# A change to a kernel

A Trainium2 kernel in Tile. Each change is traced through the code before it is run; then its result is given, and at the end why.

## The inputs

From the reference program:

~~~python
D_MODEL = 1024
BATCH = 1
SEQ = 128
DEPTH = 1
DEC_BATCH = 1
DEC_SEQ = 1024
PAST_LEN = 128
GRID_W = 64
D_RNN = 1024
RG_BLOCKS = 16
RG_BW = D_RNN // RG_BLOCKS
CONV_W = 4
RG_C = 8.0
ML_HEADS = 4
ML_DIM = 1024
ML_HD = ML_DIM // ML_HEADS
CHUNK = 64
D_FF = 4 * D_MODEL
ALPHA = (2 * DEPTH) ** 0.25
BETA = (8 * DEPTH) ** -0.25
LN_EPS = 1e-5
IN_SIZES = [D_RNN, D_RNN, ML_DIM, ML_DIM, ML_DIM, ML_DIM, 2 * D_MODEL, 2 * ML_HEADS, 2 * ML_HEADS]
D_IN = sum(IN_SIZES)
kernel_name = "bidir_rglru_mlstm_prefix_diffusion_step"
~~~

The reference program's inputs, by name, type and shape:

~~~text
x_prompt: float32 [1, 128, 1024]
x_sample: float32 [1, 1024, 1024]
state_rglru_h: float32 [1, 1, 2, 1024]
state_mlstm_C: float32 [1, 1, 2, 4, 256, 256]
state_mlstm_n: float32 [1, 1, 2, 4, 256]
state_mlstm_m: float32 [1, 1, 2, 4]
c: float32 [1, 1024]
c_ctx: float32 [1024]
w_ada: float32 [1, 1024, 6144]
b_ada: float32 [1, 6144]
w_in: float32 [1, 1024, 8208]
rg_conv_w: float32 [1, 4, 1024]
rg_conv_b: float32 [1, 1024]
rg_wa: float32 [1, 2, 16, 64, 64]
rg_ba: float32 [1, 2, 1024]
rg_wx: float32 [1, 2, 16, 64, 64]
rg_bx: float32 [1, 2, 1024]
rg_lambda: float32 [1, 2, 1024]
w_rg_proj: float32 [1, 1024, 1024]
ml_b_igate: float32 [1, 2, 4]
ml_b_fgate: float32 [1, 2, 4]
ml_gn_g: float32 [1, 1024]
w_ml_proj: float32 [1, 1024, 1024]
b_merge: float32 [1, 2048]
w_out: float32 [1, 1024, 1024]
ln_g: float32 [1, 2, 1024]
ln_b: float32 [1, 2, 1024]
w_fc: float32 [1, 1024, 4096]
b_fc: float32 [1, 4096]
w_proj: float32 [1, 4096, 1024]
b_proj: float32 [1, 1024]
~~~

## The kernel

This version passes the check below. Parts that the changes do not touch are left out, as marked.

~~~python
import numpy as np
import concourse.bass as bass
import concourse.tile as tile
from concourse import mybir
from contextlib import ExitStack
from concourse.masks import make_identity
F = mybir.dt.float32
R = mybir.dt.float32r
AF = mybir.ActivationFunctionType
OP = mybir.AluOpType
PSUM = bass.MemoryType.PSUM
DRAM = bass.MemoryType.DRAM
D = 1024
KT = 8
T = 1152
NT = 9
C = 384
NC = 3
HEADS = 4
HD = 256
VW = 258
ALPHA = 2.0 ** 0.25
EPS = 1e-5
NEG = -1.0e30
PK = {}
_n = 0
for _k, _w in (("c", 16), ("conv_w", 32), ("conv_b", 8), ("ba", 16), ("bx", 16), ("lam", 16), ("gn", 8),
               ("bm", 16), ("bfc", 32), ("bada", 32), ("gb", 1), ("m0", 1), ("h0", 16)):
    PK[_k] = _n
# ... lines 30 to 35 stand in the diff
    def pool(self, st, name, bufs=1, space=None, **k):
        if space is None:
            return st.enter_context(self.tc.tile_pool(name=name, bufs=bufs, reuse_waits="tile", **k))
        if space == PSUM:
            return st.enter_context(self.tc.tile_pool(name=name, bufs=bufs, space=space, reuse_waits="tile", **k))
        return st.enter_context(self.tc.tile_pool(name=name, bufs=bufs, space=space, **k))
    def pk(self, name, i=0, n=1, p0=0, p1=128):
        o = PK[name] + i
        return self.pack[p0:p1, o:o + n]
# ... lines 45 to 51 stand in the diff
        self.nc.scalar.activation(hi, x, AF.Copy)
        (eng or self.nc.vector).tensor_tensor(lo, x, hi.bitcast(F), OP.subtract)
    def w_prep(self, j):
        while self.ns <= j and self.ns < len(self.seq):
            self.w_dma(self.ns)
            w = self.ring.tile([128, 2, 1024], R, name="w", tag="w", bufs=4)
            s = self.stg.pop(self.ns)
            self.split(w[:, 0], w[:, 1], s, self.nc.gpsimd if self.lo_pool else None)
# ... lines 60 to 67 stand in the diff
    def tick(self, n=1):
        for _ in range(n):
            for g in list(self.sides):
                if next(g, True):
                    self.sides.remove(g)
    def drain(self, g):
        while g in self.sides:
            if next(g, True):
                self.sides.remove(g)
    def pj(self):
        return self.ps.tile([128, 512], F, name="pj", tag="pj", bufs=self.npj)
    def xb(self):
        return self.ps.tile([128, 512], F, name="xb", tag="xb", bufs=self.nxb)
    def mm3(self, out, ah, al, bh, bl, first, last, stat_b=False):
# ... lines 82 to 84 left out
        mm(out, lhsT=al, rhs=bh, start=False, stop=last)
    def group(self, w, c):
        ps = self.pj()
        for k in range(KT):
            s = slice(k * 128, k * 128 + 128)
            self.mm3(ps[:, :C], w[:, 0, s], w[:, 1, s], self.hi[c][:, k, :], self.lo[c][:, k, :], k == 0, k == KT - 1)
        return ps[:, :C]
    def hilo(self, c):
        h = self.actv.tile([128, KT, C], R, name="hi", tag=f"hi{c}")
        l = self.actv.tile([128, KT, C], R, name="lo", tag=f"lo{c}")
        return h, l
    def rstd(self, out, var):
        self.nc.scalar.activation(out, var, AF.Sqrt, bias=self.eps)
        self.nc.vector.reciprocal(out, out)
    def ln_stats(self, x):
        nc = self.nc
        st = self.small.tile([128, 2, 6], F, name="st", tag="st", bufs=3)
        mv = self.small.tile([128, 4], F, name="mv", tag="mv", bufs=4)
        for i in range(2):
            nc.vector.bn_stats(st[:, i, :], x[:, i * 512:(i + 1) * 512])
        nc.vector.bn_aggr(mv[:, 0:2], st)
        self.rstd(mv[:, 2:3], mv[:, 1:2])
        nc.vector.scalar_tensor_tensor(mv[:, 3:4], mv[:, 0:1], -1.0, mv[:, 2:3], OP.mult, OP.mult)
        return mv
    def normalise(self, out, x, mv):
# ... lines 110 to 128 stand in the diff
        seq += fc(15) + pr(14) + pr(15)
        self.seq, self.nd, self.ns, self.nu, self.stg, self.blk = seq, 0, 0, 0, {}, {}
        self.lo_pool = False
        with ExitStack() as st:
            st.enter_context(tc.manual_schedule())
            self.dram = self.pool(st, "dram", space=DRAM)
            self.gm_d = [self.dram.tile([128, T], F, name=f"gm{i}") for i in range(16)]
            self.hml_d = [self.dram.tile([128, T], F, name=f"hml{i}") for i in range(8)]
            self.a_d = self.dram.tile([36, T], F, name="a_d")
            self.wi_d = self.dram.tile([36, T], F, name="wi_d")
            self.mod_d = [[self.dram.tile([1, 1024], F, name=f"mod{i}{j}") for j in range(2)] for i in range(4)]
            self.x2_d = [self.dram.tile([128, D], F, name=f"x2{i}") for i in range(NT)]
# ... lines 141 to 149 left out
            with ExitStack() as s1:
                hrp = self.pool(s1, "hr")
                self.HR = [hrp.tile([128, 2, T], F, name=f"hr{i}", tag=f"hr{i}") for i in range(4)]
# ... lines 153 to 176 left out
    def startup(self, st):
        nc, I = self.nc, self.I
        p = self.pool(st, "start")
        self.ps = self.pool(st, "ps0", space=PSUM)
        xs, was = [], []
# ... lines 182 to 206 left out
        tp = self.ps.tile([128, 16, 2], F, name="tp", tag="tp")
# ... lines 208 to 214 left out
        self.hi, self.lo = [], []
# ... lines 216 to 226 left out
    def to_cols(self, x, dst, off, t):
        nc = self.nc
        mv = self.ln_stats(x)
        self.normalise(x, x, mv)
        for g in range(2):
            tp = self.ps.tile([128, 4, 128], F, name="tpx", tag="tpx", bufs=3)
            for i in range(4):
                nc.tensor.transpose(tp[:, i, :], x[:, (4 * g + i) * 128:(4 * g + i + 1) * 128], self.ident)
            o = dst[:, 4 * g:4 * g + 4, off:off + 128]
            if g == 0:
                nc.scalar.activation(o, tp, AF.Copy)
            else:
                nc.vector.tensor_copy(o, tp)
    def gate_rows(self, p):
        nc, O = self.nc, self.O
        row = lambda n: p.tile([128, T], F, name=n, tag=n)
# ... lines 243 to 245 left out
        for t in (R1, R2):
            nc.gpsimd.memset(t, 0.0)
        MP = p.tile([36, NT], F, name="MP", tag="MP")
        nc.gpsimd.memset(MP, 0.0)
        nc.gpsimd.memset(MR[0:36], 1.0)
# ... lines 251 to 257 stand in the diff
        yield
        f = slice(64, 100)
        nc.scalar.activation(A[f], G[f], AF.Abs)
        nc.scalar.activation(A[f], A[f], AF.Exp, scale=-1.0)
        nc.scalar.activation(A[f], A[f], AF.Ln, bias=self.ones[f, 0:1])
        nc.vector.scalar_tensor_tensor(LF[0:36], G[f], 0.0, A[f], OP.min, OP.subtract)
        yield
        scan = nc.vector.tensor_tensor_scan
        b = slice(32, 36)
        scan(Fr[0:4], MR[0:4], LF[0:4], 0.0, OP.mult, OP.add)
        yield
        scan(Fr[b][:, ::-1], MR[b][:, ::-1], LF[b][:, ::-1], 0.0, OP.mult, OP.add)
        yield
        scan(M[0:4, 0:128], LF[0:4, 0:128], G[0:4, 0:128], 0.0, OP.add, OP.max)
        scan(M[0:4, 128:T], LF[0:4, 128:T], G[0:4, 128:T], self.pk("m0", 0, 1, 0, 4), OP.add, OP.max)
        yield
        r = lambda x, lo, hi: x[b, lo:hi][:, ::-1]
        scan(r(M, 0, 128), r(LF, 0, 128), r(G, 0, 128), 0.0, OP.add, OP.max)
        scan(r(M, 128, T), r(LF, 128, T), r(G, 128, T), self.pk("m0", 0, 1, 32, 36), OP.add, OP.max)
        yield
# ... lines 278 to 299 left out
        for i, X in enumerate((R1, R2)):
            for t0 in range(0, NT, 4):
                n = min(4, NT - t0)
                tp = self.xb()
# ... lines 304 to 308 left out
    def ada_rest(self, p):
        nc, I = self.nc, self.I
        for i in range(8):
            acc = [p.tile([128, 512], F, name="aacc", tag=f"aacc{j}") for j in range(2)]
# ... lines 313 to 321 left out
            br = p.tile([1, 512], F, name="br", tag="br")
# ... lines 323 to 331 left out
    def heads(self, st):
        nc, I = self.nc, self.I
        self.npj, self.nxb = 3, 5
        self.ps = self.pool(st, "ps1", space=PSUM)
        pa = self.pool(st, "headsA")
        self.pa = pa
        ada = self.ada_rest(pa)
        self.col = pa.tile([128, NT, 2, 16], F, name="col")
        sg = ExitStack()
        gp = self.pool(sg, "grow")
        gates = self.gate_rows(gp)
        self.sides.append(gates)
        next(gates)
        self.st2, self.pb = st, None
        self.o_next = None
        for h in range(HEADS):
            kT = pa.tile([128, 2, T], F, name="kT", tag="ko", bufs=2)
            qT = pa.tile([128, 2, T], F, name="qT", tag="qT")
            V = pa.tile([128, NT, VW], F, name="V", tag="V")
            Kt = pa.tile([128, NT, HD], F, name="Kt", tag="Kt")
# ... lines 352 to 364 stand in the diff
                for k in range(KT):
                    w = (w0 if k < 4 else w1).rearrange("p a (k n) -> p a k n", n=HD)
                    self.mm3(ps[:, :HD], self.hi[c][:, k, o:o + 128], self.lo[c][:, k, o:o + 128],
                             w[:, 0, k % 4], w[:, 1, k % 4], k == 0, k == KT - 1)
                nc.scalar.activation(V[:, t, 0:HD], ps[:, :HD], AF.Copy)
                if t % 2 == 0:
                    n = min(2, NT - t)
                    tp = self.xb()
                    for a in range(n):
                        for d in range(2):
                            nc.tensor.transpose(tp[:, (2 * a + d) * 128:(2 * a + d + 1) * 128],
                                                kT[:, d, (t + a) * 128:(t + a + 1) * 128], self.ident)
                    nc.scalar.activation(Kt[:, t:t + n].rearrange("p a e -> p (a e)"), tp[:, :n * HD], AF.Copy)
                self.tick()
            if h == 0:
                self.drain(gates)
                sg.close()
                self.pb = self.pool(st, "headsB")
                self.sides.append(ada)
            pb = self.pb
            E = [pb.tile([128, NT, 128], F, name="E", tag=f"E{d}") for d in range(2)]
            Cst = [pb.tile([128, 2, VW], F, name="Cst", tag=f"C{d}") for d in range(2)]
            for d in range(2):
                r = 32 * d + h
                nc.sync.dma_start(E[d].rearrange("p n t -> p (n t)"), self.a_d[r:r + 1, :].to_broadcast([128, T]))
# ... lines 390 to 396 stand in the diff
                    e = E[(3 * d + c) % 2]
                    for t in range(((3 * d + c) // 2) * 3, ((3 * d + c) // 2) * 3 + 3):
                        nc.vector.scalar_tensor_tensor(e[:, t, :], e[:, t, :], self.col[:, t, 0, 4 * ((3 * d + c) % 2) + h:4 * ((3 * d + c) % 2) + h + 1],
                                                       self.mask[(3 * d + c) % 2], OP.add, OP.min)
                    self.tick()
            for d in range(2):
                nc.scalar.activation(E[d].rearrange("p n t -> p (n t)"), E[d].rearrange("p n t -> p (n t)"), AF.Exp)
            fill = self.filler(h)
            for t0 in range(0, NT, 4):
                n = min(4, NT - t0)
                ps = self.xb()
                for t in range(t0, t0 + n):
                    s = slice(t * 128, (t + 1) * 128)
                    for d in range(2):
                        nc.tensor.matmul(ps[:, (t - t0) * 128:(t - t0 + 1) * 128], lhsT=kT[:, d, s], rhs=qT[:, d, s],
                                         start=(d == 0), stop=(d == 1))
                for d in range(2):
                    e = E[d][:, t0:t0 + n].rearrange("p n t -> p (n t)")
# ... lines 415 to 445 stand in the diff
        self.H = H
        self.hst = self.small.tile([128, NT, 6], F, name="hst", tag="hst", bufs=2)
        order = [[0] + list(range(1, NT)), [0] + list(range(NT - 1, 0, -1))]
        steps = [(d, order[d][s]) for s in range(NT) for d in range(2)]
        seen = set()
        wps = {}
        def load_wi(i):
            if i < len(steps) and steps[i][1] > 0:
                d, t = steps[i]
                wp = pb.tile([128, 128], F, name="wp", tag="wp", bufs=5)
# ... lines 456 to 458 left out
        def pre(i):
# ... lines 460 to 463 left out
            if t > 0:
                qs = pb.tile([128, 2, 128], F, name="qs", tag="qs", bufs=3)
# ... lines 466 to 475 left out
        for i, (d, t) in enumerate(steps):
# ... lines 477 to 494 left out
            if t in seen:
                nc.vector.scalar_tensor_tensor(H[:, t, :], num[:, :HD], den, H[:, t, :], OP.mult, OP.add)
                nc.vector.bn_stats(self.hst[:, t, :], H[:, t, :])
            else:
                seen.add(t)
                nc.scalar.activation(H[:, t, :], num[:, :HD], AF.Copy, scale=den)
            if kw is not None:
                if t == 0:
                    cc = pb.tile([128, 2, VW], F, name="cc", tag="cc")
                    for k in range(2):
                        nc.scalar.activation(cc[:, k, :], up[k][:, :VW], AF.Copy)
                    nc.scalar.dma_start(O["C"][d, h].rearrange("(k p) e -> p k e", p=128), cc[:, :, 0:HD])
                    nc.scalar.dma_start(O["n"][d, h].rearrange("(k p) -> p k", p=128), cc[:, :, HD], allow_slow_non_contiguous=True)
                else:
                    o = 127 if d == 0 else 0
                    for k in range(2):
# ... lines 511 to 517 stand in the diff
        H, hst, oT = self.H, self.hst, self.oT
        mv = self.small.tile([128, NT, 2], F, name="hmv", tag="hmv")
        rs = self.small.tile([128, NT], F, name="hrs", tag="hrs")
        for t in range(NT):
            nc.vector.bn_aggr(mv[:, t, :], hst[:, t, :])
        self.rstd(rs, mv[:, :, 1])
        for d in range(2):
            nc.scalar.activation(oT[:, d, :], oT[:, d, :], AF.Sigmoid)
        yield
        for t in range(NT):
            hn = pb.tile([128, HD], F, name="hn", tag="hn", bufs=2)
            nc.vector.tensor_scalar(hn, H[:, t, :], mv[:, t, 0:1], rs[:, t:t + 1], OP.subtract, OP.mult)
            tp = self.xb()
            for d in range(2):
                nc.tensor.transpose(tp[:, d * 128:(d + 1) * 128], hn[:, d * 128:(d + 1) * 128], self.ident)
            for d in range(2):
                o = oT[:, d, t * 128:(t + 1) * 128]
                nc.vector.scalar_tensor_tensor(o, tp[:, d * 128:(d + 1) * 128], self.pk("gn", 2 * h + d), o, OP.mult, OP.mult)
            yield
        yield
        for d in range(2):
            nc.sync.dma_start(self.hml_d[2 * h + d], oT[:, d, :])
    def rg(self, st):
        nc, I, O = self.nc, self.I, self.O
        self.npj, self.nxb = 2, 0
        self.ps = self.pool(st, "ps2", space=PSUM)
        p = self.pool(st, "rg")
# ... lines 545 to 549 left out
        lam = self.pk("lam", 0, 16)
        s, s2, q, e = (sm[:, i, :] for i in range(4))
        nc.scalar.activation(e, lam, AF.Abs)
        nc.scalar.activation(e, e, AF.Exp, scale=-1.0)
        nc.vector.tensor_scalar(s, e, 2.0, None, op0=OP.add)
# ... lines 555 to 558 left out
        for n in (17, 15, 13, 11, 9, 7, 5, 3):
            nc.vector.scalar_tensor_tensor(q, q, 1.0 / n, s2, OP.add, OP.mult)
        nc.vector.scalar_tensor_tensor(q, q, 1.0, s, OP.add, OP.mult)
        nc.vector.tensor_scalar(q, q, 2.0, None, op0=OP.mult)
        nc.vector.scalar_tensor_tensor(q, lam, 0.0, q, OP.min, OP.subtract)
# ... lines 564 to 575 stand in the diff
                    nc.scalar.activation(XP[:, 2:130], ps[:, 0:128], AF.Copy)
                    nc.scalar.activation(lat(XP)[:, 0:4, 2:66], ps[:, 128:384].rearrange("p (r w) -> p r w", w=64), AF.Copy)
                else:
                    r0 = 6 * c - 2
                    nc.scalar.activation(lat(XP)[:, r0:r0 + 6, 2:66], ps.rearrange("p (r w) -> p r w", w=64), AF.Copy)
                self.tick()
            xc = p.tile([128, XW + 1], F, name="xc", tag="xc", bufs=1)
            cw = lambda k: self.pk("conv_w", k * 8 + d)
            nc.vector.tensor_scalar(xc[:, :NF], flat(0, NF), cw(0), self.pk("conv_b", d), OP.mult, OP.add)
            nc.vector.scalar_tensor_tensor(xc[:, :NF], flat(1, NF), cw(1), xc[:, :NF], OP.mult, OP.add)
            nc.vector.scalar_tensor_tensor(xc[:, :NF], flat(2, NF), cw(2), xc[:, :NF], OP.mult, OP.add)
            x = p.tile([128, T], F, name="xd", tag="xd", bufs=2)
            nc.vector.scalar_tensor_tensor(x[:, 0:128], flat(3, 128), cw(3), xc[:, 0:128], OP.mult, OP.add)
# ... lines 589 to 603 stand in the diff
            for g in range(4):
                ps = self.ps.tile([128, NC, 512], F, name="g3", tag="g3", bufs=2)
                for c in range(NC):
                    nc.tensor.matmul(ps[:, c, :C], lhsT=wt[:, g, :], rhs=x[:, c * C:(c + 1) * C], start=True, stop=True)
                o = p.tile([128, T], F, name="ri", tag=f"ri{g}")
# ... lines 609 to 614 stand in the diff
                a = p.tile([128, T], F, name="a", tag=f"a{j}")
                v = p.tile([128, T], F, name="v", tag=f"v{j}")
                nc.scalar.activation(a, r, AF.Exp, scale=c8[:, 0, j * 8 + d:j * 8 + d + 1])
# ... lines 618 to 624 stand in the diff
            for j in range(2):
# ... lines 626 to 649 stand in the diff
        self.npj, self.nxb = 3, 5
        self.ps = self.pool(st, "ps3", space=PSUM)
# ... lines 652 to 667 stand in the diff
            s = self.ring.tile([128, 1024], F, name="ws", tag="ws", bufs=2)
            nc.sync.dma_start(s, I["w_out"][i])
            self.split(tile_[:, 0], tile_[:, 1], s)
            wo[i] = tile_
        for br in range(2):
            if br == 1:
                nh = []
                for c in range(NC):
                    nh.append(self.hilo(c))
                    for i in range(4):
                        x = self.HR[i][:, :, c * C:(c + 1) * C]
                        k = slice(2 * i, 2 * i + 2)
                        self.split(nh[c][0][:, k, :], nh[c][1][:, k, :], x)
                self.hi, self.lo = [a for a, _ in nh], [b for _, b in nh]
            for d in range(8):
                g = p.tile([128, T], F, name="gmr", tag="gmr", bufs=2)
                nc.sync.dma_start(g, self.gm_d[d if br else 8 + d])
                nc.scalar.activation(g, g, AF.Sigmoid)
                if br == 1 and d >= 1:
                    if d <= 4:
# ... lines 688 to 694 stand in the diff
                    if br == 0:
                        nc.vector.tensor_tensor(m, ps, gc, OP.mult)
                    else:
                        nc.vector.tensor_tensor(gc, ps, gc, OP.mult)
                        nc.vector.tensor_tensor(m, m, gc, OP.add)
                    self.tick()
        mh = []
        for c in range(NC):
# ... lines 703 to 710 stand in the diff
        p3 = self.pool(st, "wout")
        rows = {}
        def row(n, src):
            t = p3.tile([128, D], F, name=n, tag=n[:2])
            nc.sync.dma_start(t, src.to_broadcast([128, D]))
            rows[n] = t
            return t
        row("g1c", self.mod_d[0][0])
        row("gn", I["ln_g"][0:1, :])
        row("bn", I["ln_b"][0:1, :])
        m2 = self.cp.tile([128, 2, 8, 2], F, name="m2")
        for i in range(2):
            for j in range(2):
                nc.sync.dma_start(m2[:, i, :, j], self.mod_d[1 + i][j].rearrange("o (k p) -> p (o k)", p=128),
# ... lines 725 to 730 stand in the diff
            y = p3.tile([128, D], F, name="y", tag="y", bufs=2)
            if t == 1:
                row("g1l", self.mod_d[0][1])
            g = rows["g1l" if t else "g1c"]
            for n in range(2):
                nc.vector.tensor_tensor(y[:, n * 512:(n + 1) * 512], pss[n], g[:, n * 512:(n + 1) * 512], OP.mult)
# ... lines 737 to 744 stand in the diff
            self.normalise(z, y, mv)
            xn[t] = z
        def wout(t):
            c, o = t // 3, (t % 3) * 128
            pss = []
            for n in range(2):
                ps = self.ps.tile([128, 512], F, name="wps", tag="xb", bufs=5)
                s = slice(n * 512, (n + 1) * 512)
                for k in range(KT):
# ... lines 754 to 760 stand in the diff
                h, l = self.hilo(c)
                self.hi.append(h)
                self.lo.append(l)
            z = xn.pop(t)
# ... lines 765 to 796 stand in the diff
        self.ps = self.pool(st, "ps4", space=PSUM)
        p = self.pool(st, "ffn")
        acc = [p.tile([128, D], F, name=f"acc{t}") for t in range(NT)]
        bp = p.tile([128, D], F, name="bp", tag="bp")
        nc.sync.dma_start(bp, I["b_pr"].to_broadcast([128, D]))
        hid = {}
        def fc_post(b, i, c, ps, r=None):
            s = slice(c * C, (c + 1) * C)
            if r is None:
                r = p.tile([128, C], F, name="rl", tag="rl", bufs=3)
                nc.scalar.activation(r, ps, AF.Relu, bias=self.pk("bfc", 2 * b + i))
            nc.scalar.activation(r, r, AF.Square)
            self.split(hid[b][0][:, i, s], hid[b][1][:, i, s], r)
        def fc(b):
            hid[b] = [p.tile([128, 2, T], R, name="hid", tag=f"hid{a}", bufs=2) for a in range(2)]
            if b == 0:
                ws = self.fcw
                r0 = self.relu0[0]
                for i in range(2):
                    for c in range(2):
                        fc_post(b, i, c, None, r0[:, i, c * C:(c + 1) * C])
                for i in range(2):
                    fc_post(b, i, 2, self.group(ws[i], 2))
# ... lines 820 to 826 stand in the diff
            out = []
            n_k = 2 * len(bs)
            pss = [self.ps.tile([128, 512], F, name="pps", tag="xb", bufs=5) for _ in range(2)]
            for q in range(n_k):
                b, i = bs[q // 2], q % 2
                ts = slice(t * 128, (t + 1) * 128)
                for n in range(2):
                    s = slice(n * 512, (n + 1) * 512)
                    self.mm3(pss[n], hid[b][0][:, i, ts], hid[b][1][:, i, ts], ws[q][:, 0, s], ws[q][:, 1, s],
                             q == 0, q == n_k - 1)
            for n in range(2):
                s = slice(n * 512, (n + 1) * 512)
                nc.vector.tensor_tensor(acc[t][:, s], pss[n], (bp if bs[0] == 0 else acc[t])[:, s], OP.add)
# ... lines 840 to 846 stand in the diff
        self.hi = self.lo = None
        lt = lambda n, tag: self.actv.tile([128, D], F, name=n, tag=tag)
        rows = {}
        for n, tag, src in (("g2c", "hi0", self.mod_d[3][0]), ("g2l", "lo0", self.mod_d[3][1]),
# ... lines 851 to 869 stand in the diff
    out = {}
    out["x"] = np.ascontiguousarray(np.concatenate([f("x_prompt")[0], f("x_sample")[0]]).reshape(NT, 128, D))
    colmaj = lambda w: np.ascontiguousarray(w.reshape(KT, 128, w.shape[1] // 128, 128).transpose(2, 1, 0, 3)).reshape(-1, 128, 1024)
    w = f("w_in")[0]
    out["w_in"] = colmaj(w[:, :8192])
    v = w[:, 4096:5120].reshape(2, 4, 128, HEADS, HD).transpose(3, 0, 2, 1, 4)
    out["w_v"] = np.ascontiguousarray(v).reshape(HEADS, 2, 128, 1024)
# ... lines 877 to 879 left out
    out["wg"] = colmaj(g)[0]
    out["w_ml"] = colmaj(f("w_ml_proj")[0])
    out["w_rg"] = colmaj(f("w_rg_proj")[0])
    out["w_out"] = f("w_out")[0].reshape(8, 128, D)
    out["w_fc"] = colmaj(f("w_fc")[0])
    out["w_pr"] = f("w_proj")[0].reshape(32, 128, D)
    ada = f("w_ada")[0].reshape(KT, 128, 6 * D)
    out["w_ada1"] = np.ascontiguousarray(ada[:, :, :2048])
    out["w_ada2"] = np.ascontiguousarray(ada[:, :, 2048:])
# ... lines 889 to 903 left out
    cols = lambda x: x.reshape(-1, 128).T
    rows = lambda z, parts: _rows(z, parts, w.dtype)
# ... lines 906 to 923 left out
def kernel(**inputs):
# ... lines 925 to 928 left out
    I = {k: nc.dram_tensor(f"in_{k}", v.shape, mybir.dt.from_np(v.dtype), kind="ExternalInput").ap() for k, v in arrays.items()}
    O = {k: nc.dram_tensor(f"out_{k}", s, F, kind="ExternalOutput").ap() for k, s in _OUTS.items()}
# ... lines 931 to 937 left out
~~~

## The check

Each version is built for the chip and then run in the instruction-level simulator with its race detector on. The run must end, and the outputs must be finite and agree with the reference within bounds. A version can fail by a data race, a semaphore race, a deadlock, NaN or inf, wrong values, a read of memory that it has not written, or a refusal by the build. The simulator fills memory that was never written with NaN and refuses most reads of bytes that still belong to an earlier tile. Tile gives a tile its slot at its first write; tiles of one tag take their slots in the order in which the code first writes them, while other ready work may be reordered; a deadlock over slots is found when the kernel is built.

## Change 1, to the kernel above

~~~diff
--- before.py
+++ after.py
@@ -30,6 +30,7 @@
     _n += _w
 PKN = _n
 class Kern:
+    GM = [[0, 1, 2], [3, 4, 5], [6, 7, 8], [9, 10, 11], [12, 13, 14, 15]]
     def __init__(self, tc, I, O):
         self.tc, self.nc, self.I, self.O = tc, tc.nc, I, O
         self.sides = []
@@ -45,7 +46,7 @@
     def w_dma(self, j):
         while self.nd <= j and self.nd < len(self.seq):
             s = self.ring.tile([128, 1024], F, name="ws", tag="ws", bufs=2)
-            self.nc.sync.dma_start(s, self.seq[self.nd])
+            self.nc.sync.dma_start(s, self.seq[self.nd][1])
             self.stg[self.nd] = s
             self.nd += 1
     def split(self, hi, lo, x, eng=None):
@@ -60,8 +61,9 @@
             self.blk[self.ns] = w
             self.ns += 1
             self.w_dma(self.ns)
-    def w_next(self, ahead=2):
+    def w_next(self, key, ahead=2):
         j = self.nu
+        assert self.seq[j][0] == key, (self.seq[j][0], key)
         self.nu += 1
         self.w_prep(j + ahead)
         return self.blk.pop(j)
@@ -110,19 +112,21 @@
         self.nc.scalar.activation(out, x, AF.Identity, scale=mv[:, 2:3], bias=mv[:, 3:4])
     def build(self):
         nc, tc, I = self.nc, self.tc, self.I
-        seq = [I["wg"]]
+        win = lambda d: (("in", d), I["w_in"][d])
+        seq = [("wg", I["wg"])]
         for h in range(HEADS):
-            seq += [I["w_in"][24 + 2 * h + i] for i in range(2)]
-            seq += [I["w_v"][h, i] for i in range(2)]
-            seq += [I["w_in"][16 + 2 * h + i] for i in range(2)]
-            seq += [I["w_in"][40 + 2 * h + i] for i in range(2)]
-            seq += [I["w_in"][48 + 4 * h + i] for i in range(4)]
+            seq += [win(24 + 2 * h + i) for i in range(2)]
+            seq += [(("v", h, i), I["w_v"][h, i]) for i in range(2)]
+            seq += [win(16 + 2 * h + i) for i in range(2)]
+            seq += [win(40 + 2 * h + i) for i in range(2)]
+            seq += [win(48 + i) for i in self.GM[h]]
         for d in range(8):
-            seq += [I["w_in"][d], I["w_in"][8 + d]]
-        seq += [I["w_ml"][d] for d in range(8)] + [I["w_rg"][d] for d in range(8)]
-        seq += [I["w_out"][6], I["w_out"][7]]
-        fc = lambda b: [I["w_fc"][2 * b], I["w_fc"][2 * b + 1]]
-        pr = lambda b: [I["w_pr"][2 * b], I["w_pr"][2 * b + 1]]
+            seq += [win(d), win(8 + d)]
+        seq += [win(48 + i) for i in self.GM[4]]
+        seq += [(("ml", d), I["w_ml"][d]) for d in range(8)] + [(("rg", d), I["w_rg"][d]) for d in range(8)]
+        seq += [(("out", i), I["w_out"][i]) for i in (6, 7)]
+        fc = lambda b: [(("fc", 2 * b + i), I["w_fc"][2 * b + i]) for i in range(2)]
+        pr = lambda b: [(("pr", 2 * b + i), I["w_pr"][2 * b + i]) for i in range(2)]
         seq += fc(0)
         for b in range(14):
             seq += fc(b + 1) + pr(b)
@@ -251,7 +255,7 @@
         tiles = lambda x: x.rearrange("p (n t) -> p n t", t=128)
         nc.gpsimd.memset(tiles(MR[0:4])[:, :, 0:1], 0.0)
         nc.gpsimd.memset(tiles(MR[32:36])[:, :, 127:128], 0.0)
-        w = self.w_next()
+        w = self.w_next("wg")
         for c in range(NC):
             ps = self.group(w, c)
             nc.scalar.activation(G[:, c * C:(c + 1) * C], ps, AF.Identity, bias=self.pk("gb"))
@@ -352,13 +356,13 @@
             nc.gpsimd.memset(V[:, :, HD:HD + 1], 1.0)
             nc.gpsimd.memset(V[:, :, HD + 1:VW], 0.0)
             for d in range(2):
-                w = self.w_next()
+                w = self.w_next(("in", 24 + 2 * h + d))
                 for c in range(NC):
                     ps = self.group(w, c)
                     nc.scalar.activation(kT[:, d, c * C:(c + 1) * C], ps, AF.Copy)
                     self.tick()
-            w0 = self.w_next(3)
-            w1 = self.w_next()
+            w0 = self.w_next(("v", h, 0), 3)
+            w1 = self.w_next(("v", h, 1))
             for t in range(NT):
                 ps = self.pj()
                 c, o = t // 3, (t % 3) * 128
@@ -390,7 +394,7 @@
                 nc.sync.dma_start(Cst[d][:, :, 0:HD], I["C0"][d, h].rearrange("(k p) e -> p k e", p=128))
                 nc.sync.dma_start(Cst[d][:, :, HD:VW], I["n0"][d, h])
             for d in range(2):
-                w = self.w_next()
+                w = self.w_next(("in", 16 + 2 * h + d))
                 for c in range(NC):
                     ps = self.group(w, c)
                     nc.scalar.activation(qT[:, d, c * C:(c + 1) * C], ps, AF.Copy, scale=HD ** -0.5)
@@ -415,31 +419,36 @@
                     nc.vector.tensor_tensor(e, e, ps[:, :n * 128], OP.mult)
                 next(fill, None)
             self.recur(h, qT, V, Kt, E, Cst, fill)
+            if h == HEADS - 1:
+                self.drain(ada)
+                self.sides.append(self.finalize(h))
             for _ in fill:
-                self.tick()
-            self.drain_fin = self.finalize(h)
-            self.sides.append(self.drain_fin)
-        self.drain(ada)
-        self.drain(self.drain_fin)
+                self.tick(2 if h == HEADS - 1 else 1)
+            if h < HEADS - 1:
+                self.sides.append(self.finalize(h))
+        while self.sides:
+            self.tick()
     def filler(self, h):
         nc = self.nc
         self.oT = self.pa.tile([128, 2, T], F, name="oT", tag="ko", bufs=2)
         oT = self.oT
         for d in range(2):
-            w = self.w_next()
+            w = self.w_next(("in", 40 + 2 * h + d))
             for c in range(NC):
                 ps = self.group(w, c)
                 nc.scalar.activation(oT[:, d, c * C:(c + 1) * C], ps, AF.Copy)
                 yield
-        for i in range(4):
-            g = 4 * h + i
-            w = self.w_next()
+        for g in self.GM[h]:
+            w = self.w_next(("in", 48 + g))
             for c in range(NC):
-                ps = self.group(w, c)
-                s = self.pb.tile([128, C], F, name="gs", tag="gs", bufs=2)
-                nc.scalar.activation(s, ps, AF.Identity, bias=self.pk("bm", g))
-                nc.scalar.dma_start(self.gm_d[g][:, c * C:(c + 1) * C], s)
+                self.gm_group(self.pb, w, g, c)
                 yield
+    def gm_group(self, pool, w, g, c):
+        nc = self.nc
+        ps = self.group(w, c)
+        s = pool.tile([128, C], F, name="gs", tag="gs", bufs=2)
+        nc.scalar.activation(s, ps, AF.Identity, bias=self.pk("bm", g))
+        nc.scalar.dma_start(self.gm_d[g][:, c * C:(c + 1) * C], s)
     def recur(self, h, qT, V, Kt, E, Cst, fill):
         nc, pb, O = self.nc, self.pb, self.O
         H = pb.tile([128, NT, HD], F, name="H", tag="H")
@@ -511,7 +520,8 @@
                         nc.vector.scalar_tensor_tensor(Cst[d][:, k, :], Cst[d][:, k, :], wps[i][:, o:o + 1], up[k][:, :VW],
                                                        OP.mult, OP.add)
             pre(i + 2)
-            next(fill, None)
+            if h < HEADS - 1 or i % 2 == 1:
+                next(fill, None)
             self.tick()
     def finalize(self, h):
         nc, pb = self.nc, self.pb
@@ -564,12 +574,12 @@
         nc.vector.tensor_scalar(c8[:, 0, :], q, 8.0, None, op0=OP.mult)
         nc.vector.tensor_scalar(c8[:, 1, :], q, -8.0, None, op0=OP.mult)
         hl = p.tile([128, 8, 2], F, name="hl")
-        XC, ZR = {}, {}
+        XC = {}
         flat = lambda k, n: XP[:, k:k + n]
         lat = lambda x: x[:, 131:131 + 16 * 67].rearrange("p (r w) -> p r w", w=67)
         NF = XW - 3
         def proj(d):
-            w = self.w_next()
+            w = self.w_next(("in", d))
             for c in range(NC):
                 ps = self.group(w, c)
                 if c == 0:
@@ -589,15 +599,14 @@
             nc.vector.scalar_tensor_tensor(x[:, 128:T].rearrange("p (r w) -> p r w", w=64), lat(XP)[:, :, 3:67], cw(3),
                                            lat(xc)[:, :, 0:64], OP.mult, OP.add)
             XC[d] = x
-            w = self.w_next()
-            z = p.tile([128, T], F, name="zr", tag="zr", bufs=2)
+            w = self.w_next(("in", 8 + d))
+            z = self.HR[d // 2][:, d % 2, :]
             for c in range(NC):
                 ps = self.group(w, c)
                 nc.scalar.activation(z[:, c * C:(c + 1) * C], ps, AF.Copy)
                 self.tick()
-            ZR[d] = z
         def gates(d):
-            x = XC.pop(d)
+            x = XC[d]
             wt = p.tile([128, 4, 128], F, name="wt", tag="wt", bufs=1)
             nc.sync.dma_start(wt, I["w_bd"][d])
             ri = []
@@ -609,6 +618,9 @@
                 nc.scalar.activation(o.rearrange("p (c n) -> p c n", n=C), ps[:, :, :C], AF.Sigmoid,
                                      bias=self.pk("bx" if g % 2 else "ba", (g // 2) * 8 + d))
                 ri.append(o)
+            return ri
+        def elem(d, ri):
+            x = XC.pop(d)
             av = []
             for j in range(2):
                 r = ri[2 * j]
@@ -618,7 +630,9 @@
                 nc.scalar.activation(r, r, AF.Tanh, scale=c8[:, 1, j * 8 + d:j * 8 + d + 1])
                 nc.scalar.activation(v, a, AF.Square)
                 nc.vector.scalar_tensor_tensor(v, v, 1.0, r, OP.add, OP.mult)
+                nc.vector.tensor_tensor(ri[2 * j + 1], ri[2 * j + 1], x, OP.mult)
                 av.append((a, v))
+                yield
             for j in range(2):
                 a, v = av[j]
                 nc.scalar.activation(v, v, AF.Sqrt)
@@ -626,24 +640,52 @@
                 a, v = av[j]
                 i = ri[2 * j + 1]
                 nc.vector.scalar_tensor_tensor(v, v, 1.0, i, OP.min, OP.mult)
-                nc.vector.tensor_tensor(v, v, x, OP.mult)
-                h = ri[2 * j]
+                h = v
                 scan = nc.vector.tensor_tensor_scan
                 h0 = self.pk("h0", j * 8 + d)
                 for lo, hi, init in ((0, 128, 0.0), (128, T, h0)):
                     s = (lambda y: y[:, lo:hi]) if j == 0 else (lambda y: y[:, lo:hi][:, ::-1])
                     scan(s(h), s(a), s(v), init, OP.mult, OP.add)
                 o = 127 if j == 0 else 0
-                nc.scalar.activation(hl[:, d, j:j + 1], h[:, o:o + 1], AF.Copy)
-            z = ZR.pop(d)
+                nc.vector.tensor_copy(hl[:, d, j:j + 1], h[:, o:o + 1])
+                yield
+            z = self.HR[d // 2][:, d % 2, :]
             nc.scalar.activation(z, z, AF.Gelu_apprx_tanh)
-            nc.vector.tensor_tensor(ri[0], ri[0], ri[2], OP.add)
-            nc.vector.tensor_tensor(self.HR[d // 2][:, d % 2, :], ri[0], z, OP.mult)
+            yield
+            v0, v1 = av[0][1], av[1][1]
+            nc.vector.tensor_tensor(v0, v0, v1, OP.add)
+            nc.vector.tensor_tensor(z, v0, z, OP.mult)
         proj(0)
         for d in range(8):
             if d + 1 < 8:
                 proj(d + 1)
-            gates(d)
+            else:
+                for g in self.GM[4][:2]:
+                    w = self.w_next(("in", 48 + g))
+                    for c in range(NC):
+                        self.gm_group(p, w, g, c)
+                        self.tick()
+            while self.sides:
+                self.tick()
+            self.sides.append(elem(d, gates(d)))
+        last = self.GM[4][2:]
+        ws = [self.w_next(("in", 48 + g), 2) for g in last]
+        nh, nl = [], []
+        for c in range(NC):
+            for i, g in enumerate(last):
+                self.gm_group(p, ws[i], g, c)
+                self.tick()
+            h, l = self.hilo(c)
+            nh.append(h)
+            nl.append(l)
+            for k in range(KT):
+                nc.sync.dma_start(l[:, k, :].bitcast(F), self.hml_d[k][:, c * C:(c + 1) * C])
+            if c > 0:
+                self.split(nh[c - 1], nl[c - 1], nl[c - 1].bitcast(F))
+        while self.sides:
+            self.tick()
+        self.split(nh[2], nl[2], nl[2].bitcast(F))
+        self.hi, self.lo = nh, nl
         nc.sync.dma_start(O["h"], hl)
     def branches(self, st, hrp):
         nc, I, O = self.nc, self.I, self.O
@@ -652,16 +694,6 @@
         p2 = self.pool(st, "wo")
         sm = ExitStack()
         p = self.pool(sm, "mrg")
-        self.hi, self.lo = [], []
-        for c in range(NC):
-            h, l = self.hilo(c)
-            for k in range(KT):
-                nc.sync.dma_start(l[:, k, :].bitcast(F), self.hml_d[k][:, c * C:(c + 1) * C])
-            lf = l.bitcast(F)
-            nc.scalar.activation(h, lf, AF.Copy)
-            nc.vector.tensor_tensor(l, lf, h.bitcast(F), OP.subtract)
-            self.hi.append(h)
-            self.lo.append(l)
         M = [p.tile([128, KT, C], F, name=f"M{c}", tag=f"M{c}") for c in range(NC)]
         wo = [None] * 8
         def wo_load(i, tile_):
@@ -688,7 +720,7 @@
                         wo_load(d - 1, hrp.tile([128, 2, 1024], R, name="wo", tag=f"hr{d - 1}"))
                     elif d <= 6:
                         wo_load(d - 1, p2.tile([128, 2, 1024], R, name="wo", tag=f"wo{d}"))
-                w = self.w_next()
+                w = self.w_next(("rg" if br else "ml", d))
                 for c in range(NC):
                     ps = self.group(w, c)
                     gc, m = g[:, c * C:(c + 1) * C], M[c][:, d, :]
@@ -703,8 +735,8 @@
             h, l = self.hilo(c)
             self.split(h, l, M[c])
             mh.append((h, l))
-        wo[6] = self.w_next(1)
-        wo[7] = self.w_next(0)
+        wo[6] = self.w_next(("out", 6), 1)
+        wo[7] = self.w_next(("out", 7), 0)
         sm.close()
         self.r0s = ExitStack()
         self.r0p = self.pool(self.r0s, "r0", side="right")
@@ -725,6 +757,7 @@
                                   allow_slow_non_contiguous=True)
         nc.vector.tensor_scalar(m2[:, 1], m2[:, 1], 1.0, None, op0=OP.add)
         xn = {}
+        ys = {}
         def chain(t, pss):
             x = p3.tile([128, D], F, name="xr", tag="xr", bufs=2)
             nc.sync.dma_start(x, I["x"][t])
@@ -737,8 +770,12 @@
             nc.vector.scalar_tensor_tensor(y, x, ALPHA, y, OP.mult, OP.add)
             mv = self.ln_stats(y)
             self.normalise(y, y, mv)
-            nc.gpsimd.tensor_tensor(y, y, rows["gn"], OP.mult)
-            nc.gpsimd.tensor_tensor(y, y, rows["bn"], OP.add)
+            e = nc.vector if t == NT - 1 else nc.gpsimd
+            e.tensor_tensor(y, y, rows["gn"], OP.mult)
+            e.tensor_tensor(y, y, rows["bn"], OP.add)
+            ys[t] = y
+        def chain2(t):
+            y = ys.pop(t)
             nc.sync.dma_start(self.x2_d[t], y)
             mv = self.ln_stats(y)
             z = p3.tile([128, D], F, name="z", tag="z", bufs=3)
@@ -754,7 +791,14 @@
                     self.mm3(ps, mh[c][0][:, k, o:o + 128], mh[c][1][:, k, o:o + 128], wo[k][:, 0, s], wo[k][:, 1, s],
                              k == 0, k == KT - 1)
                 pss.append(ps)
+            lo = cols(t - 3) if t >= 3 else None
             chain(t, pss)
+            if lo and t == NT - 1:
+                lo()
+            if t >= 1:
+                chain2(t - 1)
+            if lo and t < NT - 1:
+                lo()
         def cols(t):
             c, o = t // 3, (t % 3) * 128
             if t % 3 == 0:
@@ -765,32 +809,33 @@
             u = p3.tile([128, KT, 128], F, name="u", tag="u", bufs=1)
             j = 1 if t else 0
             for g in range(2):
-                tp = self.xb()
+                tp = self.pj()
                 for i in range(4):
                     k = 4 * g + i
                     nc.tensor.transpose(tp[:, i * 128:(i + 1) * 128], z[:, k * 128:(k + 1) * 128], self.ident)
                 for i in range(4):
                     k = 4 * g + i
-                    nc.vector.tensor_scalar(u[:, k, :], tp[:, i * 128:(i + 1) * 128], m2[:, 1, k, j:j + 1], m2[:, 0, k, j:j + 1],
-                                            OP.mult, OP.add)
-            self.split(self.hi[c][:, :, o:o + 128], self.lo[c][:, :, o:o + 128], u)
+                    nc.scalar.activation(u[:, k, :], tp[:, i * 128:(i + 1) * 128], AF.Identity,
+                                         scale=m2[:, 1, k, j:j + 1], bias=m2[:, 0, k, j:j + 1])
+            h, l = self.hi[c][:, :, o:o + 128], self.lo[c][:, :, o:o + 128]
+            nc.scalar.activation(h, u, AF.Copy)
+            return lambda: nc.vector.tensor_tensor(l, u, h.bitcast(F), OP.subtract)
         self.hi, self.lo = [], []
         for t in range(NT):
             wout(t)
-            if t >= 2 and t < 8:
-                cols(t - 2)
-        self.w_prep(self.nu + 1)
-        self.fcw = [self.w_next(1), self.w_next(0)]
+            if t == 4:
+                self.w_prep(self.nu + 1)
+        self.fcw = [self.w_next(("fc", 0), 1), self.w_next(("fc", 1), 0)]
+        chain2(8)
         self.relu0 = [self.r0p.tile([128, 2, 2 * C], F, name="r0", tag="r0")]
         r0 = self.relu0[0]
-        for i in range(2):
-            for c in range(2):
+        for c in range(2):
+            for i in range(2):
                 ps = self.group(self.fcw[i], c)
                 nc.scalar.activation(r0[:, i, c * C:(c + 1) * C], ps, AF.Relu, bias=self.pk("bfc", i))
-                if (i, c) == (0, 1):
-                    cols(6)
-        cols(7)
-        cols(8)
+                if c == 0:
+                    cols(6 + i)()
+        cols(8)()
     def ffn(self, st):
         nc, I, O = self.nc, self.I, self.O
         self.npj, self.nxb = 3, 5
@@ -820,7 +865,7 @@
                 self.r0s.close()
                 return
             for i in range(2):
-                w = self.w_next()
+                w = self.w_next(("fc", 2 * b + i))
                 for c in range(NC):
                     fc_post(b, i, c, self.group(w, c))
         def proj(bs, t, ws):
@@ -840,7 +885,7 @@
         fc(0)
         for b in range(14):
             fc(b + 1)
-            ws = [self.w_next(3), self.w_next(2)]
+            ws = [self.w_next(("pr", 2 * b), 3), self.w_next(("pr", 2 * b + 1), 2)]
             for t in range(NT):
                 proj([b], t, ws)
         fc(15)
@@ -851,19 +896,33 @@
                             ("lng", "hi1", I["ln_g"][1:2, :]), ("lnb", "lo1", I["ln_b"][1:2, :])):
             rows[n] = lt(n, tag)
             nc.sync.dma_start(rows[n], src.to_broadcast([128, D]))
-        ws = [self.w_next(3), self.w_next(2), self.w_next(1), self.w_next(0)]
+        ws = [self.w_next(("pr", 28 + i), 3 - i) for i in range(4)]
+        xs = {}
+        def stage_a(t):
+            nc.gpsimd.tensor_tensor(acc[t], acc[t], rows["g2l" if t else "g2c"], OP.mult)
+        def stage_b(t):
+            y = acc[t]
+            nc.vector.scalar_tensor_tensor(y, xs.pop(t), ALPHA, y, OP.mult, OP.add)
+            mv = self.ln_stats(y)
+            self.normalise(y, y, mv)
+            (nc.vector if t >= NT - 2 else nc.gpsimd).tensor_tensor(y, y, rows["lng"], OP.mult)
+        def stage_c(t):
+            y = acc[t]
+            nc.vector.tensor_tensor(y, y, rows["lnb"], OP.add)
+            nc.sync.dma_start(O["y"][t], y)
         for t in range(NT):
             x2 = lt("x2", ("hi2", "lo2")[t % 2])
             nc.sync.dma_start(x2, self.x2_d[t])
+            xs[t] = x2
             proj([14, 15], t, ws)
-            y = acc[t]
-            nc.gpsimd.tensor_tensor(y, y, rows["g2l" if t else "g2c"], OP.mult)
-            nc.vector.scalar_tensor_tensor(y, x2, ALPHA, y, OP.mult, OP.add)
-            mv = self.ln_stats(y)
-            self.normalise(y, y, mv)
-            nc.gpsimd.tensor_tensor(y, y, rows["lng"], OP.mult)
-            nc.vector.tensor_tensor(y, y, rows["lnb"], OP.add)
-            nc.sync.dma_start(O["y"][t], y)
+            stage_a(t)
+            if t >= 1:
+                stage_b(t - 1)
+            if t >= 2:
+                stage_c(t - 2)
+        stage_b(NT - 1)
+        stage_c(NT - 2)
+        stage_c(NT - 1)
 _OUTS = {"y": (NT, 128, D), "h": (128, 8, 2), "C": (2, HEADS, HD, HD), "n": (2, HEADS, HD), "m": (2, HEADS)}
 def _layout(a):
     f = lambda n: np.asarray(a[n])
~~~

### Trace

1. Hunks in order.
- `GM` splits 16 gate-merge blocks as 3,3,3,3,4. `seq` entries become (key, AP), `w_dma` takes `[1]`, and `w_next` asserts the key.
- `heads`: `finalize(3)` joins `sides` before the filler ends, and `ada` is drained earlier.
- `filler` is shortened, `gm_group` is split out, and in head 3 `recur` advances the filler on odd steps only.
- `rg`: `z` lives in `HR`; `gates` is split into `gates` and the generator `elem`; the scan runs in place on `v`; `hl` is copied by VectorE. Blocks 12 to 15 and the reload of `hml_d` into `hi{c}`/`lo{c}` move here.
- `branches`: the reload is removed. `chain` becomes `chain`/`chain2`; `cols` uses `pj`, ScalarE and a deferred `lo`; `w_prep` runs at t=4.
- `ffn` tail: three stages, skewed.

2. Do the keys match the order of use? Head h consumes `24+2h`, v, `16+2h`, `40+2h`, then `GM[h]`, as `seq` lists. In `rg`, `proj(0)` takes in 0 and 8; iterations d=0..6 call `proj(1)`..`proj(7)`; d=7 takes 48+12 and 48+13; `last` takes 62 and 63. `seq` puts `win(48 + i) for i in self.GM[4]` after the `win(d), win(8 + d)` pairs. Then ml, rg, out 6/7, and fc/pr. The tail asks for pr 28+i with `3 - i`, the old 3,2,1,0. No assertion fires on the printed calls.

3. Ring `w`, bufs=4. With 62 at position j, `w_next(…, 2)` twice prepares up to j+3. Live tiles are j..j+3, four. j+3 takes the slot of j-1 (block 61), whose three groups were emitted in iteration 7. At t=4 of the output loop `self.w_prep(self.nu + 1)` prepares fc 0 and 1 while `wo[6]` and `wo[7]` hold two slots. The other two held rg 6 and 7, finished with. Four again, so no wait on a later release.

4. Head 3: can `finalize(3)` read `oT` before the filler writes it? The filler has 6 yields for `oT` and 9 for GM. The loop over t0 = 0,4,8 calls `next` three times, and `recur` at i=1,3,..,17 nine times: 12 before the append. `oT` is complete after 6. `self.H` and `hst` are complete when `recur` returns. Three yields remain, with two ticks each, and `while self.sides` finishes the rest. For heads 0 to 2 there are 15 yields against 3+18 calls; the surplus meets `next(fill, None)`. `finalize(h)` for those is still appended after the filler and gets 6+9+6 ticks in the next head before `oT(h+1)` claims its `ko` slot. That is more than its roughly 12 advances, and head 1's other generator, `ada`, does not reduce its ticks because `tick` advances every side.

5. `rg`, the slots that `elem` keeps. `elem(d, gates(d))` evaluates `gates` at once, and `elem` runs later by ticks: two yields for j, two for scans, one after Gelu, then the end, so six advances. `proj` ticks three plus three times. Is `ri{g}`, one buffer, rewritten by `gates(d+1)` while `elem(d)` still needs it? `while self.sides: self.tick()` stands before each `gates`, so every read is emitted first. `a{j}` and `v{j}` follow the same order.

6. `xd`, bufs=2. `proj(2)` in iteration 1 writes x2 into x0's slot. `elem(0)` reads x in its first two advances through `ri[2 * j + 1] * x`. The three ticks in `proj(2)`'s first loop come before the write of `x`, so x0 has no reader left. For d=7 there is no ninth `proj`, and `elem(6)` advances by the six GM ticks. `elem(7)` gets the six ticks of `last`, then the while loop.

7. Values in `elem`. Old: min(v,1)·i, then ·x. New: i·x first, then min(v,1)·(i·x). These are equal up to rounding. `h = v` scans with `s(h), s(a), s(v)`: each output position coincides with its own input position, reversed alike for j=1, so no later input is overwritten. The second segment's columns are disjoint from the first's. Column 127 or 0 of `v` is the end state of the first segment. `v0 + v1` then replaces `ri[0] + ri[2]`, which held h before.

8. `HR` as `z`: who writes before Gelu? `nc.scalar.activation(z[:, c * C:(c + 1) * C], ps, AF.Copy)` covers 3·384 = 1152 columns in `proj(d)`. Gelu and the product are in place, and `HR` is first consumed in `branches`. SBUF in the pool falls: `zr` gave 2·4608 and `gs` takes 2·1536. PSUM is 2 `pj` banks plus 2·3 for `g3` = 8, unchanged.

9. Reload inside `rg`. Could the new `l` for c overwrite the input's low part while groups read it? At c=0 both `gm_group` calls read `self.hi[0]`/`self.lo[0]`, then `hilo(0)` and the DMAs follow. c=1 reads index 1 of the old lists, since `self.hi, self.lo = nh, nl` comes after the loop. `split(nh[0], …)` at c=1 writes `hi0`, last read at c=0. The sync DMA into `l` waits for PE work whose weights were requested earlier on that queue, so no cycle forms. `hml_d` is filled by `finalize`, all drained in `heads`. Blocks 12 to 15 of `gm_d` are written before `branches` loads them.

10. Output loop. At t=3: matmuls of tile 3, `cols(0)`, `chain(3)`, `chain2(2)`, `lo()`. `hilo(0)` takes the slots of `mh[0]`, last read by `wout(2)`; at t=6 `hilo(1)` takes `mh[1]`, last read at t=5. `z`, bufs=3: `chain2(2)` writes z2 with z0 already read. At the end z6, z7, z8 are live, and z8 takes z5's slot, read by `cols(5)` in `wout(8)`. `y`, bufs=2: `chain(t)` replaces y(t-2), finished by `chain2(t-2)` at t-1. `u`, bufs=1: each deferred `lo` is emitted before the next `cols`, at t=8 before `chain2(7)`. The groups for c=0 and 1 need cols 0..5, all emitted.

11. Operands there: ScalarE reads PSUM `tp` with [128,1] scale and bias from `m2`, the form `normalise` uses. The Trainium skill's PSUM page allows ScalarE to read PSUM. `pj` 3 plus `xb` 5 is 8 banks. `chain` at t=8 moves SBUF products to VectorE. GpSimd never receives a PSUM operand.

12. Tail. x2(t) alternates `hi2`/`lo2`; `stage_b(t-1)` runs at t, before x2(t+1) reuses its slot. Last trip: a(8), b(7), c(6); then b(8), c(7), c(8). All nine outputs leave once, with gain before bias.

13. Weighing: no fault was followed to a failure. The riskiest access is the overwrite of `lo{c}` in `rg` while old groups still run; it closes on the order of `gm_group` before `hilo(c)` and on the late assignment of `self.hi`. Left-out lines could hold another `w_next` call; nothing printed suggests it. The forecast is a pass.

Verdict before the run: it passes the check (chance of passing: 87 in 100).

### Result

The version passed the check.

## Why change 1 passed

A near version deadlocked:

~~~text
DeadlockException: Deadlock detected!
Tile ws_7999 (needed by I-8000, InstDMACopy from kernel.py::49) is waiting for a slot of tag 'ws' (without tag= or offset=, a tile's tag is its name) of pool 'ring' (bufs=2); all of that tag's slots are held by ws_7771, ws_7881.
Tile zr_7883 (needed by I-7909, InstActivation from kernel.py::606) is waiting for a slot of tag 'zr' (without tag= or offset=, a tile's tag is its name) of pool 'rg' (bufs=2); all of that tag's slots are held by zr_7488, zr_7663.
[cut]
~~~

From that version to this one (the hunks that bear on the fault; 8 others are left out):

~~~diff
--- before.py
+++ after.py
@@ -575,5 +575,5 @@
         nc.vector.tensor_scalar(c8[:, 1, :], q, -8.0, None, op0=OP.mult)
         hl = p.tile([128, 8, 2], F, name="hl")
-        XC, ZR = {}, {}
+        XC = {}
         flat = lambda k, n: XP[:, k:k + n]
         lat = lambda x: x[:, 131:131 + 16 * 67].rearrange("p (r w) -> p r w", w=67)
@@ -601,10 +601,9 @@
             XC[d] = x
             w = self.w_next(("in", 8 + d))
-            z = p.tile([128, T], F, name="zr", tag="zr", bufs=2)
+            z = self.HR[d // 2][:, d % 2, :]
             for c in range(NC):
                 ps = self.group(w, c)
                 nc.scalar.activation(z[:, c * C:(c + 1) * C], ps, AF.Copy)
                 self.tick()
-            ZR[d] = z
         def gates(d):
             x = XC[d]
@@ -632,4 +631,5 @@
                 nc.scalar.activation(v, a, AF.Square)
                 nc.vector.scalar_tensor_tensor(v, v, 1.0, r, OP.add, OP.mult)
+                nc.vector.tensor_tensor(ri[2 * j + 1], ri[2 * j + 1], x, OP.mult)
                 av.append((a, v))
                 yield
@@ -641,6 +641,5 @@
                 i = ri[2 * j + 1]
                 nc.vector.scalar_tensor_tensor(v, v, 1.0, i, OP.min, OP.mult)
-                nc.vector.tensor_tensor(v, v, x, OP.mult)
-                h = ri[2 * j]
+                h = v
                 scan = nc.vector.tensor_tensor_scan
                 h0 = self.pk("h0", j * 8 + d)
@@ -651,25 +650,41 @@
                 nc.vector.tensor_copy(hl[:, d, j:j + 1], h[:, o:o + 1])
                 yield
-            z = ZR.pop(d)
+            z = self.HR[d // 2][:, d % 2, :]
             nc.scalar.activation(z, z, AF.Gelu_apprx_tanh)
             yield
-            nc.vector.tensor_tensor(ri[0], ri[0], ri[2], OP.add)
-            nc.vector.tensor_tensor(self.HR[d // 2][:, d % 2, :], ri[0], z, OP.mult)
+            v0, v1 = av[0][1], av[1][1]
+            nc.vector.tensor_tensor(v0, v0, v1, OP.add)
+            nc.vector.tensor_tensor(z, v0, z, OP.mult)
         proj(0)
         for d in range(8):
             if d + 1 < 8:
                 proj(d + 1)
+            else:
+                for g in self.GM[4][:2]:
+                    w = self.w_next(("in", 48 + g))
+                    for c in range(NC):
+                        self.gm_group(p, w, g, c)
+                        self.tick()
             while self.sides:
                 self.tick()
             self.sides.append(elem(d, gates(d)))
-        ws = [self.w_next(("in", 48 + g), 2 - i) for i, g in enumerate(self.GM[4])]
+        last = self.GM[4][2:]
+        ws = [self.w_next(("in", 48 + g), 2) for g in last]
+        nh, nl = [], []
         for c in range(NC):
-            for i, g in enumerate(self.GM[4]):
+            for i, g in enumerate(last):
                 self.gm_group(p, ws[i], g, c)
                 self.tick()
-            if c == 0:
-                self.w_prep(self.nu)
+            h, l = self.hilo(c)
+            nh.append(h)
+            nl.append(l)
+            for k in range(KT):
+                nc.sync.dma_start(l[:, k, :].bitcast(F), self.hml_d[k][:, c * C:(c + 1) * C])
+            if c > 0:
+                self.split(nh[c - 1], nl[c - 1], nl[c - 1].bitcast(F))
         while self.sides:
             self.tick()
+        self.split(nh[2], nl[2], nl[2].bitcast(F))
+        self.hi, self.lo = nh, nl
         nc.sync.dma_start(O["h"], hl)
     def branches(self, st, hrp):
~~~

The most fragile place is a tile of `proj(d + 1)` taking a slot that the delayed `elem(d - 1)` still reads. In `proj`, three ticks precede the writes of `x` and `z`. A further three follow, one after each `z` copy. `elem` needs six advances, with Gelu in the fifth and the last product in the sixth.

The near version had `z = p.tile([128, T], F, name="zr", tag="zr", bufs=2)`. The write of `zr_7883` (likely z of d=2) needs a slot while `zr_7488` and `zr_7663` hold both. The reads that would free the older one are emitted later: Gelu stands behind I-7909 on the same ScalarE, and the last product needs Gelu's result. The `ws` line does not follow from `zr` alone: `w_prep` emits the split of `ws_7771` before the load of `ws_7881`, hence before I-7909. The split's second half, on VectorE, stands behind the write of `x`, which likely waits on `xd`.

Now `z = self.HR[d // 2][:, d % 2, :]` gives every d its own bytes, so no slot rotates.

`xd` had the same fault by the code: `v*x` for j=1 stood in advance four, after the write of `x`. The product with `x` now sits in advances one and two. The cut message does not show that tag.

Before change 1, `gates(d)` ran whole before `proj(d + 2)`, which protected `zr`. The rule, from the message: a tile waits until a slot of its tag is free.

On a chip. No chip run of this version is shown, and a pass in the simulator leaves that open.

The trace in hindsight. The forecast was right. Step 6 decided most: x0 has no reader left once three ticks have passed, because the product with `x` moved into the first two advances; the near diff shows that move. Step 8 establishes who writes `z`, but counts the removed `zr` only as space ("`zr` gave 2·4608") and does not see that leaving a two-slot tag is what avoids the deadlock. Step 13 therefore ranks `lo{c}` as riskiest, whereas the near run broke on `zr`. Recounted: six advances, 15 filler yields, 12 calls before the append, eight PSUM banks. The pass settles the doubt over another `w_next` call in left-out lines, since an unexpected key would trip the assertion.

To carry over. When work is turned into a generator advanced by ticks inside the next iteration's code, count for each rotating tag how many ticks precede its next first write, and whether the old tile's last read falls within them.
